# A change to a kernel

A Trainium2 kernel in raw Bass. Each change is traced through the code before it is run; then its result is given, and at the end why.

## The inputs

From the reference program:

~~~python
D_MODEL = 1024
BATCH = 1
SEQ = 512
DEPTH = 1
SB_HEADS = 8
SB_HEAD_DIM = 64
SB_WIDTH = SB_HEADS * SB_HEAD_DIM
SB_BLOCK = 128
GDN_HEADS = 4
GDN_HEAD_DIM = 128
GDN_WIDTH = GDN_HEADS * GDN_HEAD_DIM
GDN_CONV = 4
GDN_CHUNK = 64
D_MIX = SB_WIDTH + GDN_WIDTH
D_IN = 3 * SB_WIDTH + 4 * GDN_WIDTH + 2 * GDN_HEADS
PEER_HEADS = 8
PEER_NKEYS = 128
PEER_EXPERTS = PEER_NKEYS * PEER_NKEYS
PEER_DKEY = 256
PEER_HALF = PEER_DKEY // 2
PEER_TOPK = 16
PEER_TOKEN_BLOCK = 128
EPS = 1e-6
kernel_name = 'hybrid_stickbreak_gdn_peer'
_drawn_inputs = setup_inputs
def setup_inputs(seed: int = 0) -> dict:
    key = jax.random.key(seed)
    ks = jax.random.split(key, 17)
    f32 = jnp.float32
    L = DEPTH
    def nrm(k, shape, scale):
        return jax.random.normal(k, shape, f32) * scale
    def gain(k, shape):
        return 1.0 + 0.02 * jax.random.normal(k, shape, f32)
    dt = jnp.exp(jax.random.uniform(ks[8], (L, GDN_HEADS), f32, math.log(1e-3), math.log(1e-1)))
    return {
        'x': jax.random.normal(ks[0], (BATCH, SEQ, D_MODEL), f32),
        'norm1_g': gain(ks[1], (L, D_MODEL)),
        'w_in': nrm(ks[2], (L, D_MODEL, D_IN), D_MODEL ** -0.5),
        'sb_q_norm_g': gain(ks[3], (L, SB_HEAD_DIM)),
        'sb_k_norm_g': gain(ks[4], (L, SB_HEAD_DIM)),
        'sb_out_norm_g': gain(ks[5], (L, SB_HEAD_DIM)),
        'gdn_conv_w': nrm(ks[6], (L, GDN_CONV, 3 * GDN_WIDTH), GDN_CONV ** -0.5),
        'gdn_a_log': jnp.log(jax.random.uniform(ks[7], (L, GDN_HEADS), f32, 1.0, 16.0)),
        'gdn_dt_bias': dt + jnp.log(-jnp.expm1(-dt)),
        'gdn_out_norm_g': gain(ks[9], (L, GDN_HEAD_DIM)),
        'w_out': nrm(ks[10], (L, D_MIX, D_MODEL), D_MIX ** -0.5),
        'norm2_g': gain(ks[11], (L, D_MODEL)),
        'peer_w_q': nrm(ks[12], (L, D_MODEL, PEER_HEADS * PEER_DKEY), D_MODEL ** -0.5),
        'peer_keys1': nrm(ks[13], (L, PEER_HEADS, PEER_NKEYS, PEER_HALF), PEER_HALF ** -0.5),
        'peer_keys2': nrm(ks[14], (L, PEER_HEADS, PEER_NKEYS, PEER_HALF), PEER_HALF ** -0.5),
        'peer_u': nrm(ks[15], (L, PEER_EXPERTS, D_MODEL), D_MODEL ** -0.5),
        'peer_v': nrm(ks[16], (L, PEER_EXPERTS, D_MODEL), PEER_TOPK ** -0.5),
    }
def setup_inputs(seed=0):
    import zlib
    import numpy as np
    out = dict(_drawn_inputs(seed))
    spreads = {}
    factors = {'sb_q_norm_g': 5.552,
     'sb_k_norm_g': 6.448,
     'sb_out_norm_g': 3.399,
     'gdn_out_norm_g': 15.256,
     'norm2_g': 13.034}
    for name, (base, spread) in spreads.items():
        noise = np.random.default_rng([zlib.crc32(name.encode()), seed]).standard_normal(out[name].shape)
        drawn = base * np.exp(spread * noise) if base else spread * noise
        out[name] = __import__('jax').numpy.asarray(drawn.astype(out[name].dtype))
    for name, factor in factors.items():
        out[name] = (out[name] * factor).astype(out[name].dtype)
    return out
~~~

## The kernel

This version passes the check below. Parts that the changes do not touch are left out, as marked.

~~~python
import math
from contextlib import ExitStack
import concourse.bass as bass
from concourse import mybir
ALU = mybir.AluOpType
ACT = mybir.ActivationFunctionType
AX = mybir.AxisListType
F32 = mybir.dt.float32
I32 = mybir.dt.int32
U32 = mybir.dt.uint32
P = 128
D = 1024
T = 512
NT = T // P
DC = D // P
SBH, SBD = 8, 64
SBW = SBH * SBD
GH, GD = 4, 128
# ... lines 19 to 23 left out
PH, NKEYS, HALF, TOPK = 8, 128, 128, 16
NS = 2 * PH
SEL = PH * TOPK
# ... lines 27 to 30 left out
GT = 2
NG = NT // GT
TG = GT * P
BLOCK_COL = {"gq": COL_GQ, "gk": COL_GQ + GW, "gv": COL_GQ + 2 * GW, "z": COL_Z,
             "sq": 0, "sk": SBW, "sv": 2 * SBW}
CHANNELS = ("gq", "gk", "gv")
BLOCKS = [["gk", "gq", "gv", "z", "sk", "sq", "sv"], ["sk", "sq", "sv", "gk", "gq", "gv", "z"]]
WCOLS = 256
NBLK = 2 * len(BLOCKS[0])
NUNIT = 2 * NBLK
WRING = [3, 2]
AT_ONCE = [4, 2, 1, 1]
def step_heads(t, i):
    n = AT_ONCE[t]
    return [i % 2 + 2 * (hh + n * (i // 2)) for hh in range(n)]
# ... lines 46 to 51 stand in the diff
CHOSEN = {(i - 1) * SEL + CHOOSE_AT + CHOOSE_EVERY * h: (i, h) for i in range(1, NT) for h in range(PH)}
CHOSEN.update({n: (0, h) for h, n in enumerate([0, 1] + [24 + CHOOSE_EVERY * h for h in range(PH - 2)])})
PARTS = 3
PART_AT = {n + part: (i, h, part) for n, (i, h) in CHOSEN.items() for part in range(PARTS)}
SOFT = {n + 2: (i * PH + h) // UH for n, (i, h) in CHOSEN.items() if h % UH == UH - 1}
def spread(main, extra):
    out, j = [], 0
    for i, m in enumerate(main):
        out.append(m)
# ... lines 61 to 64 left out
def unit(g, u):
    b, k = divmod(u, 2)
    return BLOCKS[g][b // 2], b % 2, k
def unit_of(g, name, part, k):
    return 4 * BLOCKS[g].index(name) + 2 * part + k
def inverse(t):
# ... lines 71 to 88 stand in the diff
def first_group():
    after = {0: [("ga", 0, 0)], 1: [("silu", 0, 0), ("ga", 0, 1)], 4: [("silu", 0, 3), ("sqr", 0, 0)],
# ... lines 91 to 98 stand in the diff
        at.append(("proj", 0, u))
        at += after[u] if u in after else [("silu", 0, u - 1)] if 1 <= u <= 12 else []
    chains = []
# ... lines 102 to 112 stand in the diff
    return out + route(1)
def second_group():
    out = [("ht", 1, i) for i in range(DC)]
    norms = {3: ("sn", 2, 1), 5: ("sback", 2, 1), 6: ("sback", 3, 1), 7: ("sn", 2, 0), 9: ("sback", 2, 0), 10: ("sback", 3, 0)}
    for u in range(12):
# ... lines 118 to 131 stand in the diff
DELTA = 140
LEVELS = DELTA + 8
RECUR = LEVELS + 4 * NL
MIXED = RECUR + 20
END = MIXED + 14
def delta_places():
    a, b = GT, GT + 1
    out = [(DELTA, ("bc", a, 0)), (DELTA + 1, ("bc", b, 0)), (DELTA + 2, ("kk", a, 0)), (DELTA + 3, ("kk", b, 0)),
           (DELTA + 4, ("qk", a, 0)), (DELTA + 5, ("qk", b, 0)), (DELTA + 6, ("mv", a, 0)), (DELTA + 7, ("mk", a, 0))]
# ... lines 141 to 143 left out
    out += [(n, ("nw", a, 0)), (n + 2, ("vn", a, 0)), (n + 4, ("os", a, 0)), (n + 5, ("mv", b, 0)), (n + 5, ("mk", b, 0)),
            (n + 6, ("on", a, 0)), (n + 8, ("nw", b, 0)), (n + 9, ("mix", a, 0)), (n + 10, ("vn", b, 0)), (n + 11, ("mix", a, 1)),
            (n + 12, ("os", b, 0)), (n + 14, ("on", b, 0))]
    n = MIXED
    return out + [(n, ("wo", a, 0)), (n + 2, ("add", a, 0)), (n + 4, ("wo", a, 1)), (n + 6, ("add", a, 1)), (n + 6, ("mix", b, 0)),
                  (n + 7, ("mix", b, 1)), (n + 8, ("wo", b, 0)), (n + 10, ("add", b, 0)), (n + 12, ("wo", b, 1)), (n + 14, ("add", b, 1))]
def places():
    at = {}
    steps = second_group()
    at.setdefault(SCALE_AT, []).append(("xsc", 1, 0))
    total, done = sum(c for _, c in steps), 0.0
    for step, c in steps:
        at.setdefault(BEGIN + int(done / total * (DELTA - BEGIN)), []).append(step)
        done += c
    for n, step in delta_places():
        at.setdefault(n, []).append(step)
    at.setdefault(END + 1, []).append(("n2", 2, 0))
    for j, step in enumerate(route(2)):
        at.setdefault(END + 9 + 3 * j, []).append(step)
    at.setdefault(2 * SEL + 64, []).append(("n2", 3, 0))
    for j, step in enumerate(route(3)):
        at.setdefault(2 * SEL + 86 + 2 * j, []).append(step)
    return at
def banks_of(step, turn):
    kind, t, i = step
    a, b = [(4, 5), (6, 7), (0, 1), (2, 3)][t]
    if kind in ("bc", "os") or kind == "y" and 1 <= i < NL - 1:
        return [a, b]
    if kind in ("kk", "x", "mk", "nw"):
        return [a]
    if kind in ("qk", "y", "mv", "vn"):
        return [b]
    if kind == "z":
        return [(STICKS.index((t, i)) % 3) + (0 if t < GT else 1)]
    if kind == "o":
        return [3 if t < GT else 0]
    if kind in ("mix", "wo") and t < GT:
        return [(a, b)[i]]
    if kind in ("h2T", "q", "s"):
        return [turn % 4]
    if kind in ("mix", "wo") or kind == "sback" and t >= GT:
        return [2 + turn % 2]
    if kind in ("ht", "proj", "ss", "sback") or kind == "ga" and i != 1:
        return [turn % 4 if t == 0 or kind == "sback" else 2 + turn % 2]
    return []
def layer_kernel(nc, x, norm1_g, w_in, w_ab, sb_q_norm_g, sb_k_norm_g, sb_out_norm_g, gdn_conv_w, gdn_a_log,
# ... lines 190 to 194 left out
    u_d, v_d = peer_u[0], peer_v[0]
    BEFORE, AT = first_group(), places()
    ORDER = BEFORE + [step for n in sorted(AT) for step in AT[n]]
    USE, filled_so_far, turn = {}, [0] * 8, 0
    for step in ORDER:
# ... lines 200 to 203 left out
        turn += len(got) == 1 and step[0] not in ("kk", "x", "mk", "nw", "qk", "y", "mv", "vn", "z", "o")
    BEFORE_USES = {b: max(n for step, (bb, n) in USE.items() if bb == b) for b in (4, 5, 6, 7)}
    UNITS_DONE = [step for step in ORDER if step[0] == "proj" and unit(step[1], step[2])[0] in CHANNELS]
    NORMED = [step for step in ORDER if step[0] == "sn"]
    with ExitStack() as ctx:
        def sb(name, shape, dt=F32):
            return ctx.enter_context(nc.sbuf_tensor(name, shape, dt))
        def sem(name):
            return ctx.enter_context(nc.semaphore(name))
# ... lines 213 to 222 left out
        xs = at(0, NT, D)
# ... lines 224 to 227 left out
        swap = at(202.5, P)
# ... lines 229 to 231 left out
        rs_k, rq, rq2, brs, lnrs = (at(188 + 0.0625 * i, NT, GH) for i in range(5))
        xsc, xss = at(188.375, NT), at(188.5625, NT)
# ... lines 234 to 244 left out
        stage = {"sk": [at(142.25, GT, SBW), at(174, GT, SBW)], "sq": [at(146.25, GT, SBW), at(178, GT, SBW)]}
        squares = [at(150.25, GT, SBW), at(182, GT, SBW)]
# ... lines 247 to 260 left out
        osb_sq = [at(8, SBW), at(12, SBW), at(182, GT, SBW)]
        mixT = [at(k, DC, P) for k in (8, 12, 118, 118)]
        h2 = at(102, D)
        w_out_s = [[at(48 + 4 * c, D) for c in range(DC)], [at(k, D) for k in (194.5, 198.5, 178, 110, 114, 162, 166, 170)]]
        w_q_s = [[at(16 + 8 * c if c < 4 else 138 + 8 * (c - 4), NS * HALF) for c in range(DC)],
# ... lines 266 to 271 stand in the diff
        eid = [at(89 + 0.5 * i, SEL).bitcast(U32) for i in range(2)]
        gates = [at(90 + 0.5 * i, SEL) for i in range(2)]
        dots, gel, wt = (at(91 + 0.5 * i, SEL) for i in range(3))
        eidT = [at(92.5 + 0.125 * i, UK).bitcast(U32) for i in range(2 * PH // UH)]
        wT = at(93.5, UK)
# ... lines 277 to 299 left out
        quarter = st[:, 3, 32 - NQ:]
        ab = sb("ab", [P, NT, 2 * GH])
        gt = sb("gt", [P, 10, NT, GH])
        g_, beta, ngc, egc, nbe, ekd, etot, gt1, gt2, gt3 = (gt[:, i] for i in range(10))
        psum = ctx.enter_context(nc.psum_tensor("psum", [P, 8, 512], F32))
        bank = [psum[:, i] for i in range(8)]
# ... lines 306 to 311 stand in the diff
        bank_read = [sem(f"bank{b}_read") for b in range(8)]
        s = {n: sem(n) for n in (
            "ident_rdy", "consts", "g1_in", "par_in", "wab_in", "wout_in", "wq_in", "keys_in", "g2_in",
            "xss_rdy", "diag_rdy", "conv_done", "silu_done", "gsq_rdy", "rs_rdy", "gate_dve", "gate_act",
            "sq_rdy", "snorm", "qd_rdy", "decT_add", "dec_rdy", "s_rdy", "on_rdy", "osq_rdy", "osn_rdy",
            "l_rdy", "sp_rdy", "r_ps",
            "h2_rdy", "h2p_rdy", "picked", "best_rdy", "e_out", "eid_rdy", "eidT_rdy", "u_free", "v_free",
            "dots_rdy", "gel_rdy", "z_clear", "z_rdy", "y_out", "stored")}
        def filled(kind, t, i=0, slot=0):
            b, n = USE[kind, t, i, slot]
            return bank_full[b], n
        def read(kind, t, i=0, slot=0):
            b, n = USE[kind, t, i, slot]
            return bank_read[b], n
        def bank_for(kind, t, i=0, slot=0):
            return bank[USE[kind, t, i, slot][0]]
        def heads(v):
            return v.rearrange("p (h i) -> p h i", h=GH)
        def half_of(v, lv, second):
            return v.rearrange("p (n two z) -> p n two z", two=2, z=1 << lv)[:, :, second]
        def halves_of(v, lv, second):
# ... lines 333 to 338 stand in the diff
        pars = [(cwc[:], gdn_conv_w),
                (abc[:, 0:GH], gdn_a_log[0].partition_broadcast(P)),
                (abc[:, GH:2 * GH], gdn_dt_bias[0].partition_broadcast(P)),
                (ggc[:], gdn_out_norm_g[0].rearrange("(p o) -> p o", o=1))]
        for k, g in enumerate((sb_q_norm_g, sb_k_norm_g, sb_out_norm_g)):
            for half in range(2):
                pars.append((sgc[half * SBD:(half + 1) * SBD, k:k + 1], g[0].rearrange("(p o) -> p o", o=1)))
        block = ctx.enter_context(nc.Block())
        @block.sync
        def _(sp):
            def w_block(g, b):
                block_ = BLOCK_COL[BLOCKS[g][b // 2]] // WCOLS + b % 2
                slot = b % WRING[g]
                if b >= WRING[g]:
                    sp.wait_ge(*filled("proj", g, 2 * (b - WRING[g]) + 1))
                sp.dma_start(wbuf[g][slot], w_in[block_]).then_inc(w_block_in[g][slot], 16)
            for t in range(GT):
                sp.dma_start(xs[:, t], x_d[:, t]).then_inc(x_in[t], 16)
# ... lines 357 to 371 left out
            sp.wait_ge(*filled("proj", 0, NUNIT - 1))
            sp.wait_ge(*filled("sback", 1, 0))
            for c in range(DC):
                sp.dma_start(w_q_s[0][c], w_q_d[:, c]).then_inc(s["wq_in"], 16)
            sp.wait_ge(*filled("os", 0))
# ... lines 377 to 380 left out
            sp.wait_ge(*filled("wo", 1, 1))
            for t in range(GT, NT):
                sp.dma_start(xs[:, t], x_d[:, t]).then_inc(x_in[t], 16)
# ... lines 384 to 386 left out
            sp.wait_ge(*filled("ss", 1, 1))
            sp.dma_start(w_out_s[1][2], w_out_d[:, 2]).then_inc(s["wout_in"], 16)
            for t in range(GT, NT):
# ... lines 390 to 393 left out
            sp.wait_ge(*filled("mk", 3))
# ... lines 395 to 397 left out
            sp.wait_ge(*filled("os", 3))
            for c in (0, 1):
                sp.dma_start(w_out_s[1][c], w_out_d[:, c]).then_inc(s["wout_in"], 16)
            sp.wait_ge(*read("os", 3, 0, 1))
            sp.wait_ge(s["on_rdy"], NT)
            for c in (0, 1, 2, 6):
                sp.dma_start(w_q_s[1][c], w_q_d[:, c]).then_inc(s["wq_in"], 16)
            sp.wait_ge(*filled("mix", 3, 1))
            sp.dma_start(keysT, keys_t[0].rearrange("a d n -> d a n")).then_inc(s["keys_in"], 16)
            sp.wait_ge(*filled("wo", 3, 1))
            for c in (3, 4, 5, 7):
                sp.dma_start(w_q_s[1][c], w_q_d[:, c]).then_inc(s["wq_in"], 16)
            for i in range(NT):
                sp.wait_ge(s["y_out"], i + 1)
                for q in range(NQ):
                    sp.dma_start(out_d[q * UK:(q + 1) * UK, i], xs[q::NQ, i]).then_inc(s["stored"], 16)
            sp.wait_ge(s["stored"], 16 * NQ * NT)
        @block.gpsimd
        def _(pool):
            pool.memset(ones[:], 1.0)
            pool.drain()
            def tri(dst, src, op, base, cm, step, fill):
                return pool.affine_select(out=dst, in_=src, compare_op=op, fill=fill, base=base,
                                          pattern=[[step, P]], channel_multiplier=cm)
# ... lines 422 to 433 left out
            pool.affine_select(out=quarter, in_=ones[:, 0:NQ], compare_op=ALU.is_ge, fill=0.0, base=0,
                               pattern=[[-UK, NQ]], channel_multiplier=1)
# ... lines 436 to 446 left out
            pool.affine_select(out=quarter, in_=quarter, compare_op=ALU.is_ge, fill=0.0, base=UK - 1,
                               pattern=[[UK, NQ]], channel_multiplier=-1)
            pool.tensor_copy(swap.rearrange("p (r q) -> p r q", q=NQ), ident[:].rearrange("p (q r) -> p r q", q=NQ))
# ... lines 450 to 453 left out
            def gather_u(i, c):
                n = i * SEL + c
                if c % TOPK == 0:
                    pool.wait_ge(s["eid_rdy"], i * PH + c // TOPK + 1)
                if n >= UB:
                    pool.wait_ge(s["u_free"], n - UB + 1)
                pool.indirect_dma_start(u_row[n % UB], None, u_d, bass.IndirectOffsetOnAxis(ap=eid[i % 2][:, c:c + 1], axis=0)
                                        ).then_inc(u_in[n % UB], 16)
            def gather_v(k, j):
                n = k * UK + j
# ... lines 464 to 486 stand in the diff
                b, n = USE[kind, t, i, slot]
                if n > 1:
                    pe.wait_ge(bank_read[b], n - 1)
                return bank[b]
            def project(g, u):
                name, part, k = unit(g, u)
                slot, b = u // 2 % WRING[g], u // 2
                ps = claim("proj", g, u)
# ... lines 495 to 497 left out
                for dc in range(DC):
                    if u == 0:
                        pe.wait_ge(*read("ht", g, dc))
# ... lines 501 to 504 left out
                mm.then_inc(filled("proj", g, u)[0], 1)
            def gate_steps(g, i):
                if i == 0:
                    ps = claim("ga", g, 0)
                    pe.wait_ge(s["wab_in"], 16)
                    for dc in range(DC):
                        pe.wait_ge(*read("ht", g, dc))
# ... lines 512 to 515 left out
                    mm.then_inc(filled("ga", g, 0)[0], 1)
                elif i == 2:
                    ps = claim("ga", g, 2)
# ... lines 519 to 524 left out
                    pe.matmul(ps[:, 2 * n:3 * n], ones[:], gall, start=True, stop=True).then_inc(filled("ga", g, 2)[0], 1)
            def attention(kind, t, i):
                n, w = STICKS.index((t, i)), AT_ONCE[t] * P
                width = (t + 1) * w
                g = t // GT
                if kind == "z":
                    ps = claim("z", t, i)
                    if i == 0:
                        pe.wait_ge(s["consts"], 1)
                        for tt in range(g * GT, t + 1):
                            pe.wait_ge(*read("sback", tt, 1))
                        pe.wait_ge(*read("sback", t, 0))
                    pe.matmul(ps[:, t * w:width], ident[:], sb_mask.unsqueeze(1).to_broadcast([P, AT_ONCE[t], P]),
                              start=True, stop=False, skip_group_check=True)
                    for kb in range(t + 1):
                        for hh, h in enumerate(step_heads(t, i)):
                            r = slice((h % 2) * SBD, (h % 2 + 1) * SBD)
                            mm = pe.matmul(ps[:, kb * w + hh * P:kb * w + (hh + 1) * P],
                                           skT[kb // GT][r, h // 2, kb % GT * P:(kb % GT + 1) * P],
                                           sqT[g][r, h // 2, t % GT * P:(t % GT + 1) * P],
                                           start=False, stop=False, skip_group_check=True)
# ... lines 546 to 555 left out
                else:
                    ps = claim("o", t, i)
                    if i == 0:
                        for u in range(unit_of(g, "sv", 0, 0), unit_of(g, "sv", 1, 1) + 1):
                            pe.wait_ge(*read("proj", g, u))
# ... lines 561 to 566 left out
            def delta(kind, t, i):
# ... lines 568 to 571 left out
                if kind == "bc":
# ... lines 573 to 576 left out
                    mm.then_inc(filled("bc", t)[0], 1)
                    for h in range(GH):
                        mm = pe.matmul(b[:, cols[h]], brs[:, t, h:h + 1].to_broadcast([P, P]), ident[:], start=True, stop=True)
                    mm.then_inc(filled("bc", t, 0, 1)[0], 1)
                elif kind == "kk":
                    a = claim("kk", t)
                    pe.wait_ge(*read("bc", t, 0, 1))
# ... lines 584 to 621 left out
                elif kind in ("mk", "mv"):
                    ps = claim(kind, t)
                    src, units = (gkT, 4) if kind == "mk" else (gvT, 12)
# ... lines 625 to 628 left out
                elif kind == "nw":
                    a = claim("nw", t)
                    pe.wait_ge(*read("mk", t))
# ... lines 632 to 634 left out
                    mm.then_inc(filled("nw", t)[0], 1)
                elif kind == "vn":
                    b = claim("vn", t)
                    pe.wait_ge(*read("mv", t))
                    pe.wait_ge(*read("nw", t))
# ... lines 640 to 643 left out
                    mm.then_inc(filled("vn", t)[0], 1)
                elif kind == "os":
                    a, b = claim("os", t), claim("os", t, 0, 1)
                    pe.wait_ge(*read("vn", t))
# ... lines 648 to 651 left out
                    mm.then_inc(filled("os", t)[0], 1)
                    for h in range(GH):
                        mm = pe.matmul(b[:, cols[h]], kd[t][:, h], nv[t][:, h], start=True, stop=True)
                    mm.then_inc(filled("os", t, 0, 1)[0], 1)
            def step_(kind, t, i):
                if kind == "ht":
                    ps = claim("ht", t, i)
                    pe.wait_ge(s["diag_rdy"], t + 1)
                    for k in range(GT):
                        mm = pe.matmul(ps[:, k * P:(k + 1) * P], xs[:, GT * t + k, i * P:(i + 1) * P], diag[t][:, k], start=True, stop=True)
                    mm.then_inc(filled("ht", t, i)[0], 1)
                elif kind == "proj":
                    project(t, i)
                elif kind == "ga":
                    gate_steps(t, i)
                elif kind == "ss":
                    ps = claim("ss", t, i)
                    pe.wait_ge(s["gsq_rdy"], 2 * t + i + 1)
                    for k in range(GT):
                        for h in range(GH):
                            mm = pe.matmul(ps[:, k * GH + h:k * GH + h + 1], gsq[t][:, h, k * P:(k + 1) * P], ones[:, 0:1],
                                           start=True, stop=True)
# ... lines 674 to 680 stand in the diff
                    mm.then_inc(filled("sback", t, i)[0], 1)
                elif kind in ("z", "r", "o"):
                    attention(kind, t, i)
                elif kind == "mix":
                    ps = claim("mix", t, i)
                    if i == 0:
# ... lines 687 to 692 left out
                    mm.then_inc(filled("mix", t, i)[0], 1)
                elif kind == "wo":
                    ps = claim("wo", t, i)
                    for a in range(2):
                        pe.wait_ge(*read("mix", t, a))
# ... lines 698 to 701 left out
                    mm.then_inc(filled("wo", t, i)[0], 1)
# ... lines 703 to 719 left out
                elif kind == "s":
                    ps = claim("s", t, i)
                    pe.wait_ge(*read("q", t, i))
                    pe.wait_ge(s["keys_in"], 16 * (t // GT + 1))
                    for j in range(4 * i, 4 * i + 4):
                        mm = pe.matmul(ps[:, j % 4 * NKEYS:(j % 4 + 1) * NKEYS], qs[t % 2][:, j], keysT[:, j], start=True, stop=True)
# ... lines 726 to 744 stand in the diff
                    for jj in range(j, j + NQ):
# ... lines 746 to 768 stand in the diff
                tiles = of(g)
                if i == 1:
                    act.wait_ge(s["par_in"], 16 * len(pars))
                    act.preload_act_table_set("natural_log_exp_and_others")
                    if g == 0:
                        act.activation(ea, abc[:, 0:GH], ACT.Exp)
                    act.wait_ge(s["gate_dve"], 3 * g + 1)
                    act.activation(gt2[:, tiles], gt2[:, tiles], ACT.Exp)
                    act.activation(gt3[:, tiles], ab[:, tiles, GH:], ACT.Exp, scale=-1.0)
                    act.drain()
                    act.activation(gt2[:, tiles], gt2[:, tiles], ACT.Ln, bias=1.0).then_inc(s["gate_act"], 1)
                elif i == 2:
                    act.wait_ge(*filled("ga", g, 2))
                    act.preload_act_table_set("natural_log_exp_and_others")
                    sums = bank_for("ga", g, 2)[:, 0:3 * GT * GH].rearrange("p (a t h) -> p a t h", a=3, t=GT)
                    act.mul(ngc[:, tiles], sums[:, 0], -1.0)
                    act.activation(egc[:, tiles], sums[:, 0], ACT.Exp)
                    act.activation(ekd[:, tiles], sums[:, 1], ACT.Exp)
                    act.activation(etot[:, tiles], sums[:, 2], ACT.Exp).then_inc(read("ga", g, 2)[0], 1)
                    act.wait_ge(s["rs_rdy"], 2 * g + 1)
                    act.activation(lnrs[:, tiles], rs_k[:, tiles], ACT.Ln).then_inc(s["gate_act"], 1)
            def projected(g, u):
                name, part, k = unit(g, u)
                ps = bank_for("proj", g, u)[:, 0:TG]
                act.wait_ge(*filled("proj", g, u))
                if name in CHANNELS:
                    n = UNITS_DONE.index(("proj", g, u))
# ... lines 796 to 800 left out
                else:
                    dst = sv[g] if name == "sv" else stage[name][g]
                    ins = act.copy(dst[:, k, part * WCOLS:(part + 1) * WCOLS], ps)
                ins.then_inc(read("proj", g, u)[0], 1)
            def silu(g, u):
                name, part, k = unit(g, u)
                n = UNITS_DONE.index(("proj", g, u))
# ... lines 808 to 810 left out
            def attention(kind, t, i):
                n, g = STICKS.index((t, i)), t // GT
# ... lines 813 to 825 left out
                elif kind == "r":
                    act.wait_ge(s["r_ps"], n + 1)
                    if n >= 2:
                        act.wait_ge(*filled("o", *STICKS[n - 2]))
                    act.activation(wts[g][n % 2][:, 0:width], bank_for("z", t, i)[:, 0:width], ACT.Exp).then_inc(read("z", t, i)[0], 1)
                else:
                    hs, n = step_heads(t, i), AT_ONCE[t]
                    act.wait_ge(*filled("o", t, i))
                    act.copy(osb[g][:, t % GT].rearrange("p (h d) -> p h d", d=SBD)[:, hs[0]:hs[-1] + 1:2],
                             bank_for("o", t, i)[:, 0:n * SBD].rearrange("p (h d) -> p h d", d=SBD)).then_inc(read("o", t, i)[0], 1)
            def step_(kind, t, i):
                g = t // GT
                if kind == "xsc" and t == 0:
                    act.wait_ge(x_in[1], 16)
                    act.activation(junk[0][1], xs[:, 1], ACT.Square, accum_out=xss[:, 1:2]).then_inc(s["xss_rdy"], 1)
                elif kind == "ht":
                    if t == 0 and i == 0:
                        act.wait_ge(s["g1_in"], 16)
                    act.wait_ge(*filled("ht", t, i))
                    act.activation(hT[t][:, i], bank_for("ht", t, i)[:, 0:TG], ACT.Copy, scale=g1c[:, i:i + 1]).then_inc(read("ht", t, i)[0], 1)
                elif kind == "proj":
                    projected(t, i)
                elif kind == "silu":
                    silu(t, i)
                elif kind == "ga":
                    gate_steps(t, i)
                elif kind == "sqr":
                    act.drain()
                    if i:
                        act.wait_ge(*filled("ss", t, 0))
                    act.activation(gsq[t], (gqT if i else gkT)[t], ACT.Square).then_inc(s["gsq_rdy"], 1)
                elif kind == "sn":
                    n = NORMED.index(("sn", t, i))
# ... lines 859 to 865 stand in the diff
                                   scale=sgc[:, i:i + 1]).then_inc(read("sback", t, i)[0], 1)
                elif kind in ("z", "r", "o"):
                    attention(kind, t, i)
                elif kind == "bc":
                    act.wait_ge(*filled("bc", t))
# ... lines 871 to 873 left out
                    act.activation(qdT[t], heads(bank_for("bc", t)), ACT.Exp).then_inc(s["qd_rdy"], 1)
                    act.wait_ge(*read("bc", t))
# ... lines 876 to 878 left out
                elif kind == "mk":
                    act.wait_ge(s["gate_dve"], 3 * g + 3)
                    act.wait_ge(*filled("mk", t))
                    ps = heads(bank_for("mk", t))
# ... lines 883 to 885 left out
                    ins.then_inc(read("mk", t)[0], 1)
# ... lines 887 to 892 left out
                elif kind in ("nw", "vn"):
                    act.wait_ge(*filled(kind, t))
                    act.copy((nwT if kind == "nw" else nv)[t], heads(bank_for(kind, t))).then_inc(read(kind, t)[0], 1)
                elif kind == "os":
                    act.wait_ge(*filled("os", t))
                    if t == 3:
                        act.wait_ge(s["on_rdy"], 3)
                    act.activation(og_sq[t], bank_for("os", t), ACT.Square)
                    act.copy(og[g][:, t % GT], bank_for("os", t)).then_inc(read("os", t)[0], 1)
                elif kind == "osn":
                    act.drain()
                    act.activation(osb_sq[t], osb[g] if t >= GT else osb[g][:, t], ACT.Square).then_inc(s["osq_rdy"], 1)
                elif kind == "mix":
                    act.wait_ge(*filled("mix", t, i))
                    if t == 3 and i == 0:
                        act.wait_ge(*filled("wo", 2, 1))
                    gain = ggc[:] if i else sgc[:, 2:3]
                    act.activation(mixT[t][:, 4 * i:4 * i + 4], heads(bank_for("mix", t, i)), ACT.Copy, scale=gain
                                   ).then_inc(read("mix", t, i)[0], 1)
# ... lines 912 to 926 left out
            def soft(k):
                v = gates[k * UK // SEL % 2][:, k * UK % SEL:k * UK % SEL + UK]
                act.wait_ge(s["best_rdy"], k + 1)
                act.activation(v, v, ACT.Exp).then_inc(s["e_out"], 1)
            def finish(i):
                act.wait_ge(s["v_free"], SEL * (i + 1))
                for half in range(2):
                    ins = act.copy(xs[:, i, half * 512:(half + 1) * 512], bank[6 + half])
                ins.then_inc(s["y_out"], 1)
            def load_h2(i):
                act.wait_ge(s["h2_rdy"], i + 1)
                if i:
                    act.wait_ge(s["u_free"], i * SEL)
                else:
                    for b in (4, 5):
                        act.wait_ge(bank_read[b], BEFORE_USES[b])
                for half in range(2):
                    ins = act.copy(bank[4 + half], h2[:, half * 512:(half + 1) * 512])
                ins.then_inc(s["h2p_rdy"], 1)
            def gelu(k):
                c = slice(k % (SEL // UK) * UK, (k % (SEL // UK) + 1) * UK)
                act.wait_ge(s["dots_rdy"], k + 1)
                act.activation(gel[:, c], dots[:, c], ACT.Gelu).then_inc(s["gel_rdy"], 1)
            for step in BEFORE:
                step_(*step)
            for n in range(NT * SEL + 1):
                i, c = divmod(n, SEL)
                if i and c == 0 and i < NT:
                    load_h2(i)
# ... lines 956 to 962 stand in the diff
                for step in AT.get(n, []):
                    step_(*step)
            finish(NT - 1)
        @block.vector
        def _(dve):
            def rsqrt(dst, v, n, add):
                t = st[:, 2, 0:dst.shape[-1]]
                w = st[:, 1, 0:dst.shape[-1]]
                dve.tensor_scalar(w, v, n, add, ALU.mult, ALU.add)
# ... lines 972 to 974 left out
                dve.tensor_scalar(dst.bitcast(I32), dst.bitcast(I32), -1.0, float(0x5F3759DF), ALU.mult, ALU.add)
                dve.drain()
                for _ in range(3):
# ... lines 978 to 981 left out
                    dve.scalar_tensor_tensor(dst, t, 1.5, dst, ALU.add, ALU.mult)
                    dve.drain()
            def scale_x(g):
                n = GT * g
                for k in range(GT if g else 1):
                    dve.wait_ge(x_in[n + k], 16)
                    dve.tensor_tensor_reduce(junk[g][k], xs[:, n + k], xs[:, n + k], 1.0, 0.0, ALU.mult, ALU.add,
# ... lines 989 to 995 left out
                else:
                    for i in range(2):
                        dve.wait_ge(*filled("mix", 1, i))
# ... lines 999 to 1001 left out
            def conv_unit(g, u):
                name, part, k = unit(g, u)
                n = UNITS_DONE.index(("proj", g, u))
                ch = CHANNELS.index(name) * GH + 2 * part + k
# ... lines 1006 to 1009 left out
                dve.wait_ge(*read("proj", g, u))
# ... lines 1011 to 1017 left out
                for j in range(1, CONV):
                    dve.drain()
                    ins = dve.scalar_tensor_tensor(c, r[:, j:j + TG], w[:, j:j + 1], c, ALU.mult, ALU.add)
                ins.then_inc(s["conv_done"], 1)
            def gate_steps(g, i):
                tiles = of(g)
                if i == 0:
                    dve.wait_ge(*filled("ga", g, 0))
                    dve.wait_ge(s["par_in"], 16 * len(pars))
                    ps = bank_for("ga", g, 0)[:, 0:GT * 2 * GH].rearrange("p (t c) -> p t c", t=GT)
                    dve.tensor_copy(ab[:, tiles], ps).then_inc(read("ga", g, 0)[0], 1)
# ... lines 1029 to 1031 left out
                    dve.scalar_tensor_tensor(gt2[:, tiles], gt1[:, tiles], -1.0, gt1[:, tiles], ALU.mult, ALU.min).then_inc(s["gate_dve"], 1)
# ... lines 1033 to 1054 left out
            def lengths(g, i):
                n = GT * GH
                dve.wait_ge(*filled("ss", g, i))
                dve.drain()
                dve.tensor_copy(st[:, 3, 0:n], bank_for("ss", g, i)[:, 0:n]).then_inc(read("ss", g, i)[0], 1)
# ... lines 1060 to 1068 left out
            def norm_heads(v, sq, extra):
                if len(v.shape) == 3:
                    v, sq = (a.rearrange("p t (h d) -> p (t h) d", d=SBD) for a in (v, sq))
                else:
                    v, sq = (a.rearrange("p (h d) -> p h d", d=SBD) for a in (v, sq))
                n = v.shape[1]
                ss, rs = st[:, 3, 0:n], st[:, 0, 0:n]
                dve.drain()
                dve.tensor_reduce(ss, sq, AX.X, ALU.add)
                dve.drain()
                rsqrt(rs, ss, 1.0 / SBD, EPS)
                if extra != 1.0:
                    dve.tensor_scalar(rs, rs, extra, None, ALU.mult)
                    dve.drain()
                return dve.tensor_tensor(v, v, rs.unsqueeze(2).to_broadcast([P, n, SBD]), ALU.mult)
            def attention(t, i):
# ... lines 1085 to 1090 left out
                dve.scalar_tensor_tensor(sp_[g][n % 2][:, 0:width], z, 0.0, e, ALU.max, ALU.add).then_inc(s["sp_rdy"], 1)
            def delta(kind, t, i):
# ... lines 1093 to 1095 left out
                if kind == "bc":
                    dve.wait_ge(s["qd_rdy"], t + 1)
                    dve.drain()
                    dve.tensor_tensor(decT[t], heads(bank_for("bc", t)), causal_add[:].unsqueeze(1).to_broadcast([P, GH, P]), ALU.add
                                      ).then_inc(read("bc", t)[0], 1)
                    dve.wait_ge(s["silu_done"], 12 * g + 4)
                    dve.wait_ge(*filled("bc", t, 0, 1))
                    dve.tensor_tensor(kbT[t], gkT[g][:, :, tile_], heads(bank_for("bc", t, 0, 1)), ALU.mult
                                      ).then_inc(read("bc", t, 0, 1)[0], 1)
# ... lines 1105 to 1144 left out
                elif kind == "os":
                    dve.wait_ge(*filled("os", t, 0, 1))
# ... lines 1147 to 1149 left out
                    dve.tensor_tensor(S, S, heads(bank_for("os", t, 0, 1)), ALU.add).then_inc(read("os", t, 0, 1)[0], 1)
                    dve.drain()
                    dve.engine_nop().then_inc(s["s_rdy"], 1)
                elif kind == "on":
                    ss, rs = st[:, 3, 0:GH], st[:, 0, 0:GH]
                    dve.wait_ge(*read("os", t))
                    dve.wait_ge(s["rs_rdy"], 2 * g + 2)
                    for u in range(unit_of(g, "z", 0, 0), unit_of(g, "z", 1, 1) + 1):
                        dve.wait_ge(*read("proj", g, u))
                    dve.drain()
                    dve.tensor_reduce(ss, heads(og_sq[t]), AX.X, ALU.add)
                    dve.drain()
                    dve.tensor_tensor(ss, ss, rq2[:, t], ALU.mult)
                    dve.drain()
                    rsqrt(rs, ss, 1.0 / GD, EPS)
# ... lines 1165 to 1171 left out
            def norm2(t):
                xt = xs[:, t]
# ... lines 1174 to 1179 left out
                dve.tensor_tensor_reduce(h2, xt, xt, 1.0, 0.0, ALU.mult, ALU.add, st[:, 3, 0:1])
# ... lines 1181 to 1183 left out
            def step_(kind, t, i):
                g = t // GT
                if kind == "xsc":
                    scale_x(t)
                elif kind == "proj" and unit(t, i)[0] in CHANNELS:
                    conv_unit(t, i)
                elif kind == "ga":
                    gate_steps(t, i)
                elif kind == "ss":
# ... lines 1193 to 1200 stand in the diff
                    norm_heads(osb[g] if t >= GT else osb[g][:, t], osb_sq[t], 1.0).then_inc(s["osn_rdy"], 1)
                elif kind == "add":
                    dve.wait_ge(*filled("wo", t, i))
                    xv = xs[:, t, i * 512:(i + 1) * 512]
                    dve.tensor_tensor(xv, xv, bank_for("wo", t, i), ALU.add).then_inc(read("wo", t, i)[0], 1)
                elif kind == "n2":
# ... lines 1207 to 1210 left out
                elif kind in ("bc", "kk", "qk", "x", "y", "os", "on"):
# ... lines 1212 to 1234 left out
            def choose_best(t, h):
# ... lines 1236 to 1238 left out
                dve.tensor_tensor(cand.rearrange("p (a b) -> p a b", a=TOPK), top[:, 0].unsqueeze(2).to_broadcast([P, TOPK, TOPK]),
                                  top[:, 1].unsqueeze(1).to_broadcast([P, TOPK, TOPK]), ALU.add)
# ... lines 1241 to 1246 left out
            def choose_rows(t, h):
# ... lines 1248 to 1259 left out
                dve.tensor_reduce(id1, eq1, AX.X, ALU.add)
                dve.tensor_reduce(id2, eq2, AX.X, ALU.add)
                dve.drain()
                dve.scalar_tensor_tensor(into_id[:, c], id1, float(NKEYS), id2, ALU.mult, ALU.add).then_inc(s["eid_rdy"], 1)
                if h % UH == UH - 1:
                    k = (t * PH + h) // UH
                    if k >= 2 * PH // UH:
                        dve.wait_ge(s["v_free"], (k - 2 * PH // UH + 1) * UK)
# ... lines 1268 to 1276 left out
            def weigh(k):
# ... lines 1278 to 1290 left out
                if k >= 2:
                    dve.wait_ge(s["v_free"], (k - 1) * UK)
# ... lines 1293 to 1303 left out
            for n in range(NT * SEL):
# ... lines 1305 to 1307 left out
                dve.wait_ge(u_in[n % UB], 16 * (n // UB + 1))
                dve.tensor_tensor_reduce(u_row[n % UB], u_row[n % UB], h2p, 1.0, 0.0, ALU.mult, ALU.add,
                                         dots[:, c:c + 1]).then_inc(s["u_free"], 1)
# ... lines 1311 to 1321 left out
def kernel(**inputs):
# ... lines 1323 to 1336 left out
    for name in ("x", "norm1_g", "w_in", "w_ab", "sb_q_norm_g", "sb_k_norm_g", "sb_out_norm_g", "gdn_conv_w", "gdn_a_log",
# ... lines 1338 to 1340 left out
        args.append(nc.dram_tensor(f"in_{name}", v.shape, _mybir.dt.from_np(v.dtype), kind="ExternalInput").ap())
# ... lines 1342 to 1345 left out
~~~

## The check

Each version is built for the chip and then run in the instruction-level simulator with its race detector on. The run must end, and the outputs must be finite and agree with the reference within bounds. A version can fail by a data race, a semaphore race, a deadlock, NaN or inf, wrong values, a read of memory that it has not written, or a refusal by the build. The simulator fills memory that was never written with NaN and refuses most reads of bytes that still belong to an earlier tile.

## Change 1, to the kernel above

~~~diff
--- before.py
+++ after.py
@@ -46,6 +46,7 @@
 UH = 2
 UK = UH * TOPK
 NQ = P // UK
+LAG = UK + 4
 UNITS = NT * PH // UH
 ZG, ZW = 36, 32
 CHOOSE_AT, CHOOSE_EVERY = SEL - 15, 14
@@ -71,18 +72,15 @@
     return [("bc", t, 0), ("kk", t, 0)] + [(kind, t, lv) for lv in range(NL) for kind in ("x", "y")]
 def recur(t):
     return [("nw", t, 0), ("vn", t, 0), ("os", t, 0), ("on", t, 0)]
-def stick(tiles):
+def stick(tiles, ahead):
     steps = [(t, i) for t in tiles for i in range(SBH // AT_ONCE[t])]
     out = []
-    for k in range(len(steps) + 2):
-        if k < len(steps):
-            out.append(("z",) + steps[k])
-        if 1 <= k <= len(steps):
-            out.append(("r",) + steps[k - 1])
-        if k >= 2:
-            out.append(("o",) + steps[k - 2])
+    for k in range(len(steps) + ahead + 1):
+        for kind, behind in (("z", 0), ("r", ahead), ("o", ahead + 1), ("sp", 1)):
+            if 0 <= k - behind < len(steps):
+                out.append((kind,) + steps[k - behind])
     return out
-STICKS = [step[1:] for tiles in ([0, 1], [2, 3]) for step in stick(tiles) if step[0] == "z"]
+STICKS = [step[1:] for tiles in ([0, 1], [2, 3]) for step in stick(tiles, 2) if step[0] == "z"]
 def route(t):
     return [("h2T", t, 0), ("h2T", t, 1), ("q", t, 0), ("q", t, 1), ("s", t, 0), ("q", t, 2), ("s", t, 1),
             ("q", t, 3), ("s", t, 2), ("s", t, 3)]
@@ -91,8 +89,8 @@
              5: [("ss", 0, 0), ("silu", 0, 4), ("ga", 0, 2)], 8: [("silu", 0, 7), ("sqr", 0, 1)],
              9: [("ss", 0, 1), ("silu", 0, 8)],
              10: [("silu", 0, 9), ("qk", 0, 0), ("qk", 1, 0)], 13: [("mv", 0, 0)], 14: [("mv", 1, 0), ("mk", 0, 0)],
-             15: [("mk", 1, 0)], 19: [("sn", 0, 1)], 20: [("sback", 0, 1)],
-             21: [("sback", 1, 1)], 23: [("sn", 0, 0)], 24: [("sback", 0, 0)], 25: [("sback", 1, 0)]}
+             15: [("mk", 1, 0)], 18: [("sn", 0, 1)], 19: [("sn", 1, 1)], 20: [("sback", 0, 1)],
+             21: [("sback", 1, 1)], 22: [("sn", 0, 0)], 23: [("sn", 1, 0)], 24: [("sback", 0, 0)], 25: [("sback", 1, 0)]}
     head, late = [], []
     for u in range(NUNIT):
         at = head if u <= 5 else late
@@ -102,11 +100,11 @@
     for a, b in zip(inverse(0), inverse(1)):
         chains += [a, b]
     out = [("xsc", 0, 0)] + [("ht", 0, i) for i in range(DC)] + head + spread(late, chains)
-    out += [("z", 0, 0), ("z", 0, 1), ("nw", 0, 0), ("r", 0, 0), ("vn", 0, 0), ("r", 0, 1), ("o", 0, 0), ("os", 0, 0),
+    out += [("z", 0, 0), ("z", 0, 1), ("nw", 0, 0), ("sp", 0, 0), ("r", 0, 0), ("vn", 0, 0), ("sp", 0, 1), ("r", 0, 1), ("o", 0, 0), ("os", 0, 0),
             ("o", 0, 1), ("on", 0, 0), ("osn", 0, 0), ("z", 1, 0), ("z", 1, 1), ("nw", 1, 0), ("mix", 0, 1),
-            ("r", 1, 0), ("vn", 1, 0), ("mix", 0, 0), ("r", 1, 1), ("o", 1, 0), ("wo", 0, 0), ("z", 1, 2), ("o", 1, 1),
-            ("add", 0, 0), ("wo", 0, 1), ("r", 1, 2), ("add", 0, 1), ("n2", 0, 0), ("z", 1, 3), ("os", 1, 0), ("o", 1, 2),
-            ("r", 1, 3)]
+            ("sp", 1, 0), ("r", 1, 0), ("vn", 1, 0), ("mix", 0, 0), ("sp", 1, 1), ("r", 1, 1), ("o", 1, 0), ("wo", 0, 0), ("z", 1, 2), ("o", 1, 1),
+            ("add", 0, 0), ("wo", 0, 1), ("sp", 1, 2), ("r", 1, 2), ("add", 0, 1), ("n2", 0, 0), ("z", 1, 3), ("os", 1, 0), ("o", 1, 2),
+            ("sp", 1, 3), ("r", 1, 3)]
     out += route(0)[:2] + [("o", 1, 3), ("on", 1, 0), ("osn", 1, 0), ("q", 0, 0), ("mix", 1, 1), ("mix", 1, 0), ("s", 0, 0),
                            ("wo", 1, 0), ("choose", 0, 0), ("wo", 1, 1), ("add", 1, 0), ("add", 1, 1), ("n2", 1, 0),
                            ("q", 0, 1), ("s", 0, 1), ("q", 0, 2), ("s", 0, 2), ("q", 0, 3), ("s", 0, 3)]
@@ -118,14 +116,14 @@
         out.append(("proj", 1, u))
         if u in norms:
             out.append(norms[u])
-    out += stick([2, 3]) + [("osn", 2, 0), ("ga", 1, 0)]
+    out += stick([2, 3], 2) + [("osn", 2, 0), ("ga", 1, 0)]
     for u in range(12, NUNIT):
         out.append(("proj", 1, u))
         if 13 <= u <= 24:
             out.append(("silu", 1, u - 1))
         out += {13: [("ga", 1, 1)], 16: [("sqr", 1, 0)], 17: [("ss", 1, 0)], 18: [("ga", 1, 2)], 20: [("sqr", 1, 1)],
                 21: [("ss", 1, 1)]}.get(u, [])
-    cost = {"ht": 0.4, "proj": 1.5, "silu": 0.0, "ga": 0.5, "sqr": 0.0, "ss": 0.7, "x": 0.8, "y": 0.8, "add": 0.8, "sn": 0.9, "sback": 0.6, "o": 0.5, "bc": 1.2,
+    cost = {"ht": 0.4, "proj": 1.5, "silu": 0.0, "sp": 0.5, "r": 0.5, "ga": 0.5, "sqr": 0.0, "ss": 0.7, "x": 0.8, "y": 0.8, "add": 0.8, "sn": 0.9, "sback": 0.6, "o": 0.5, "bc": 1.2,
             "kk": 0.8, "qk": 0.8, "mk": 0.6, "mv": 0.6, "nw": 0.8, "os": 1.2, "on": 1.2, "mix": 0.6, "wo": 2.0}
     return [(step, cost.get(step[0], 1.0)) for step in out]
 SCALE_AT, BEGIN = 18, 20
@@ -266,6 +264,7 @@
                  [at(138 + 8 * c, NS * HALF) for c in range(DC)]]
         keysT = at(130, NS, NKEYS)
         UB, VB = 8, 8
+        TAIL = NT * SEL - UK
         v_row = [at(16 + 4 * i, D) for i in range(VB)]
         u_row = [at(48 + 4 * i, D) for i in range(UB)]
         zrows = [at(80, UK * ZG), at(84.5, UK * ZG)]
@@ -306,6 +305,7 @@
         h2p = psum[:, 4:6].rearrange("p a b -> p (a b)")
         u_in = [sem(f"u_in{i}") for i in range(UB)]
         v_in = [sem(f"v_in{i}") for i in range(VB)]
+        tail_in = [sem(f"tail_in{i}") for i in range(UB)]
         w_block_in = [[sem(f"w{g}{i}_in") for i in range(WRING[g])] for g in range(NG)]
         x_in = [sem(f"x{t}_in") for t in range(NT)]
         bank_full = [sem(f"bank{b}_full") for b in range(8)]
@@ -333,6 +333,14 @@
             return v.rearrange("p h (n two z) -> p (h n) two z", two=2, z=1 << lv)[:, :, second]
         def of(g):
             return slice(g * GT, (g + 1) * GT)
+        def v_place(n):
+            m = n - TAIL
+            if m < 0:
+                return v_row[n % VB], v_in[n % VB], n // VB + 1, n - VB + 1
+            s_, turn_ = m % (VB + UB), m // (VB + UB)
+            if s_ < VB:
+                return v_row[s_], v_in[s_], TAIL // VB + turn_ + 1, n - (VB + UB if turn_ else VB) + 1
+            return u_row[s_ - VB], tail_in[s_ - VB], turn_ + 1, n - VB - UB + 1
         def unit_rows(j):
             group, place = j % NQ, j // NQ
             return group, place, group * (UK // NQ) + place
@@ -464,23 +472,25 @@
                 at_ = unit_rows(j)[2]
                 if j == 0:
                     pool.wait_ge(s["eidT_rdy"], k + 1)
-                if n >= VB:
-                    pool.wait_ge(s["v_free"], n - VB + 1)
-                pool.indirect_dma_start(v_row[n % VB], None, v_d,
+                row, landed, _, free = v_place(n)
+                if free > 0:
+                    pool.wait_ge(s["v_free"], free)
+                if n == TAIL + VB:
+                    pool.wait_ge(s["u_free"], NT * SEL)
+                pool.indirect_dma_start(row, None, v_d,
                                         bass.IndirectOffsetOnAxis(ap=eidT[k % (2 * PH // UH)][:, at_:at_ + 1], axis=0)
-                                        ).then_inc(v_in[n % VB], 16)
+                                        ).then_inc(landed, 16)
             pool.wait_ge(*filled("wo", 1, 1))
-            for n in range(NT * SEL + UK):
-                k, j = divmod(n, UK)
+            for n in range(NT * SEL + LAG):
                 if n < NT * SEL:
                     gather_u(*divmod(n, SEL))
                 if n == UK // 2:
                     pool.memset(zrows[0], 0.0)
                     pool.memset(zrows[1], 0.0).then_inc(s["z_clear"], 1)
-                if k == 1 and j == 0:
+                if n == LAG:
                     pool.wait_ge(*filled("q", 1, 3))
-                if k >= 1:
-                    gather_v(k - 1, j)
+                if n >= LAG:
+                    gather_v(*divmod(n - LAG, UK))
         @block.tensor
         def _(pe):
             def claim(kind, t, i=0, slot=0):
@@ -674,7 +684,7 @@
                     mm.then_inc(filled("ss", t, i)[0], 1)
                 elif kind == "sback":
                     ps = claim("sback", t, i)
-                    pe.wait_ge(s["snorm"], NORMED.index(("sn", t // GT * GT, i)) + 1)
+                    pe.wait_ge(s["snorm"], NORMED.index(("sn", min(t, GT), i)) + 1)
                     for c in range(SBH // 2):
                         mm = pe.transpose(ps[:, c * P:(c + 1) * P], stage["sk" if i else "sq"][t // GT][:, t % GT, c * P:(c + 1) * P],
                                           ident[:])
@@ -726,19 +736,18 @@
                     mm.then_inc(filled("s", t, i)[0], 1)
                 elif kind in ("bc", "kk", "qk", "x", "y", "mk", "mv", "nw", "vn", "os"):
                     delta(kind, t, i)
+            def load_y(i):
+                if i:
+                    pe.wait_ge(s["y_out"], i)
+                else:
+                    for b in (6, 7):
+                        pe.wait_ge(bank_read[b], BEFORE_USES[b])
+                for half in range(2):
+                    pe.wait_ge(*read("wo", i, half))
+                    pe.matmul(bank[6 + half], swap, xs[:, i, half * 512:(half + 1) * 512], start=True,
+                              stop=False, skip_group_check=True)
             def rows(k, j):
-                i = k * UK // SEL
                 if j == 0:
-                    if k % (SEL // UK) == 0:
-                        if i:
-                            pe.wait_ge(s["y_out"], i)
-                        else:
-                            for b in (6, 7):
-                                pe.wait_ge(bank_read[b], BEFORE_USES[b])
-                        for half in range(2):
-                            pe.wait_ge(*read("wo", i, half))
-                            pe.matmul(bank[6 + half], swap, xs[:, i, half * 512:(half + 1) * 512], start=True,
-                                      stop=False, skip_group_check=True)
                     pe.wait_ge(s["z_rdy"], k + 1)
                 last = k % (SEL // UK) == SEL // UK - 1 and j + NQ == UK
                 for half in range(2):
@@ -746,23 +755,27 @@
                         n = k * UK + jj
                         group, place, at_ = unit_rows(jj)
                         z0 = at_ * ZG - place * (ZG - ZW)
+                        row, landed, times, _ = v_place(n)
                         if half == 0:
-                            pe.wait_ge(v_in[n % VB], 16 * (n // VB + 1))
+                            pe.wait_ge(landed, 16 * times)
                         mm = pe.matmul(bank[6 + half][group * UK:(group + 1) * UK],
                                        zrows[k % 2][:, z0:z0 + ZW],
-                                       v_row[n % VB][:, half * 512:(half + 1) * 512],
+                                       row[:, half * 512:(half + 1) * 512],
                                        start=False, stop=last, skip_group_check=True)
                         if half:
                             mm.then_inc(s["v_free"], 1)
             pe.wait_ge(s["ident_rdy"], 1)
             for step in BEFORE:
                 step_(*step)
-            for n in range(NT * SEL + UK):
+            for n in range(NT * SEL + LAG):
+                i, c = divmod(n - LAG - 2, SEL)
+                if c == 0 and 0 <= i < NT:
+                    load_y(i)
                 for step in AT.get(n, []):
                     step_(*step)
-                k, j = divmod(n, UK)
-                if k >= 1 and j % NQ == NQ - 1:
-                    rows(k - 1, j - NQ + 1)
+                k, j = divmod(n - LAG, UK)
+                if k >= 0 and j % NQ == NQ - 1:
+                    rows(k, j - NQ + 1)
         @block.scalar
         def _(act):
             def gate_steps(g, i):
@@ -859,7 +872,11 @@
                     if n:
                         act.wait_ge(s["snorm"], n)
                     act.drain()
-                    act.activation(squares[g], stage["sk" if i else "sq"][g], ACT.Square).then_inc(s["sq_rdy"], 1)
+                    rows_of = stage["sk" if i else "sq"][g]
+                    if g:
+                        act.activation(squares[g], rows_of, ACT.Square).then_inc(s["sq_rdy"], 1)
+                    else:
+                        act.activation(squares[g][:, t], rows_of[:, t], ACT.Square).then_inc(s["sq_rdy"], 1)
                 elif kind == "sback":
                     act.wait_ge(*filled("sback", t, i))
                     act.activation((skT if i else sqT)[g][:, :, t % GT * P:(t % GT + 1) * P], heads(bank_for("sback", t, i)), ACT.Copy,
@@ -956,7 +973,7 @@
                 if n and n % UK == 0:
                     gelu(n // UK - 1)
                     act.preload_act_table_set("natural_log_exp_and_others")
-                if i and c == UK:
+                if i and c == LAG:
                     finish(i - 1)
                 if n in SOFT:
                     soft(SOFT[n])
@@ -1193,8 +1210,11 @@
                     lengths(t, i)
                 elif kind == "sn":
                     dve.wait_ge(s["sq_rdy"], NORMED.index(("sn", t, i)) + 1)
-                    norm_heads(stage["sk" if i else "sq"][g], squares[g], 1.0 if i else SBD ** -0.5).then_inc(s["snorm"], 1)
-                elif kind == "r":
+                    v, sq = stage["sk" if i else "sq"][g], squares[g]
+                    if g == 0:
+                        v, sq = v[:, t], sq[:, t]
+                    norm_heads(v, sq, 1.0 if i else SBD ** -0.5).then_inc(s["snorm"], 1)
+                elif kind == "sp":
                     attention(t, i)
                 elif kind == "osn":
                     dve.wait_ge(s["osq_rdy"], t + 1)
~~~

### Trace

1. The diff, hunk by hunk.
 - `LAG = UK + 4` = 36.
 - `stick(tiles, ahead)` adds an "sp" step and puts r two behind z and o three behind.
 - `first_group`: four "sn" steps instead of two, and "sp" before each "r".
 - `second_group`: `stick([2, 3], 2)` and two cost entries.
 - `TAIL` = 480; eight semaphores `tail_in`; `v_place`.
 - Pool: `gather_v` through `v_place`, lag 36, and a `u_free` wait.
 - PE: the `sback` wait index; `load_y` split from `rows`; rows read `v_place`.
 - Act: "sn" squares one tile when g is 0; `finish` at c == 36.
 - DVE: "sn" per tile when g is 0; `attention` now hangs on "sp".

2. `LAG` on Pool. The loop runs n = 0..547. `gather_v(*divmod(n - LAG, UK))` starts at n = 36 with (0,0) and ends at 547 with 511, giving (15,31). `pool.wait_ge(*filled("q", 1, 3))` moves to n == 36, the same trip as the first v gather and ahead of it. Those bytes (16 KiB up, `w_q_s[0]`) are therefore still guarded.

3. `v_place` by hand.
 - n = 479: slot 7, times 479//8+1 = 60, free 472.
 - n = 480: m = 0, slot 0, times 60+0+1 = 61, free 473. Slot 0 was last used by n = 472, whose release is count 473.
 - n = 488: m = 8, `u_row[0]`, `tail_in[0]`, times 1, free 473.
 - n = 496: m = 16, `v_row[0]`, times 62, free 496-16+1 = 481. The previous user 480 releases at 481.
 - n = 504: `u_row[0]`, times 2, free 489. The previous user is 488.
 - n = 511: `u_row[7]`, free 496. The previous user is 495.
 Each place has its own semaphore. The second gather on it is issued only after PE has waited for the first, so no two DMAs in flight share one. The Trainium skill warns against exactly that sharing, and it does not occur.

4. Can a v row land in `u_row` while the DVE still uses it? The DVE writes `u_row` in `tensor_tensor_reduce(...).then_inc(s["u_free"], 1)`. At n == 488 Pool waits `u_free` >= 512, so every dot has completed, and 489..511 follow on the same issuing queue. Could this wait hang? `gather_v` 488 is issued at trip 524, after all 512 `gather_u`. Dot 511 needs no v row past those that PE can already consume. `weigh(14)`'s wait is `v_free` >= 13*32 = 416, and that row was gathered at trip 451. It closes.

5. Groups of four in `rows`. Row j+3 needs free (n+3)-7 = n-4, at or below what the preceding group released. Landed waits stand on half 0 for all four, and `v_free` is attached to the half 1 matmuls, which complete in order. No cycle.

6. `load_y` timing. divmod(n-38, 128) has c == 0 with i = 0..3 at n = 38, 166, 294, 422; negative i is excluded. The first `rows` call for k = 4i is at n-36 = 128i+3, so n = 39, 167, 295, 423, one trip after its load. The last `rows` of the earlier tile is n = 35+128i = 163, 291, 419, before the load. The `start=True` clear of banks 6 and 7 thus falls between tiles. Cross-engine order: `finish(i-1)` runs at Act n = 164, waits `v_free` 128 (PE n = 163), and increments `y_out`, which PE waits for at 166. Act needs nothing of PE after 163 there. `xs` is protected by `read("wo", i, half)`; tile 2 is added by about n = 210, ahead of 294. The i = 0 branch keeps `BEFORE_USES` for 6 and 7.

7. Other `v_free` waiters. `choose_rows` for k = 8 (i=2, h=1) stands near n = 257 and waits 32, and k = 15 near 469 waits 256. Rows released by then are about n-36. `weigh(k)` waits (k-1)*32; its last row is gathered at 32(k-1)-1+36 = 32k+3, before unit k's dots finish. The larger lag does not turn any of these into a cycle.

8. "sn" in group 0. The sk block is index 4, so units 16..19 with k = u%2 the tile: tile 0 from 16 and 18, tile 1 from 17 and 19. sn(0,1) stands after 18, sn(1,1) after 19. sq: tile 0 from 20 and 22, tile 1 from 21 and 23; sn at 22 and 23. Every column is copied before its square, and `act.drain()` stands between. `NORMED` becomes (0,1),(1,1),(0,0),(1,0),(2,1),(2,0). `min(t, GT)` gives 0, 1, 2, 2, all present; sback(1,0) waits `snorm` 4.

9. Shapes in step 8: `v[:, t]` is two-dimensional, so `norm_heads` takes its else branch, n = 8, and the broadcast is [P,8,64]. Entries 0..7 of `st[:, 3]` stay clear of `quarter` (28..31). `squares[0]` and `stage` are later overlaid by `w_q_s[0]`. The load waits `filled("sback", 1, 0)`, which now follows all four norms. No exposed read.

10. `stick` with ahead 2. Trip k issues z[k], r[k-2], o[k-3], sp[k-1]. z takes three banks, so z[k] claims the bank of z[k-3], whose release is by r[k-3], issued in trip k-1. That is enough, and PE's part of r[k-3] lies before z[k], so no cycle. sp(n) is at trip n+1 and r(n) at n+2, so `sp_rdy` comes in time. `wts[g][n%2]`: r(n) waits `filled("o", n-2)`, issued in trip n+1. `STICKS` keeps its z order. `banks_of` returns [] for "sp", so turns are unchanged. In the first group sp stands exactly where the DVE acted on r.

11. Is `sp_[g][n % 2]` still safe? Formerly Act z(n) came after Act r(n-2), which waits `r_ps` n-1, so sp(n) through `l_rdy` would have been ordered after PE's r(n-2) even without its own wait. Now Act z(n) precedes Act r(n-2) in trip n. Then sp(n) at trip n+1 needs an explicit `r_ps` wait on the DVE, and Act's log buffer needs an explicit `sp_rdy` wait. Both would stand in the omitted DVE lines 1085-1090 and Act lines 813-825. If they are there, neither can hang: PE r(n-2) is at trip n, sp(n-2) at n-1. The printed lines neither show a missing wait nor prove one.

12. Semaphores: eight more than before, roughly a hundred in total, against the 256 on the core, of which some are reserved. No new SBUF bytes. The tail matmul operand `u_row` is SBUF fp32 of the same shape as `v_row`. Costs only shift group 1 steps between n = 20 and 139, in one common order for all engines, still before `DELTA`.

13. Weighing. No printed line yields a certain fault. The riskiest new access is the v gather into `u_row`, closed by `pool.wait_ge(s["u_free"], NT * SEL)`. The remaining doubt is step 11: a data race on `sp_` or the log buffer, should a wait have been left to transitivity. The forecast is a pass, with a data race as the likeliest alternative.

Verdict before the run: it passes the check (chance of passing: 75 in 100).

### Result

The version passed the check. It also gave the right result on a Trainium2 chip.

## Why change 1 passed

A near version deadlocked:

~~~text
DeadlockException: Deadlock detected!
simulate(): machine quiescent with 13 timeline(s) still parked — deadlock:
  Core 0: PE waits for ACT, ACT waits for PE.
  Core 0: PE is stuck at I-6858 (EventSemaphore, just before kernel.py:747): y_out (Sem191) is 0 and must be >= 1. ACT I-9417 (TensorCopy, kernel.py:951) would add 1, but comes 1 instruction after I-9416, where ACT is stuck; 3 more instructions would add to it.
  Core 0: ACT is stuck at I-9416 (TensorCopy, kernel.py:951): v_free (Sem186) is 124 and must be >= 128. PE I-6894 (Matmult, kernel.py:761) would add 1, but comes 27 instructions after I-6858, where PE is stuck; 387 more instructions would add to it.
  Core 0: PL is stuck at
~~~

From that version to this one:

~~~diff
--- before.py
+++ after.py
@@ -769,6 +769,6 @@
                 step_(*step)
             for n in range(NT * SEL + LAG):
-                i, c = divmod(n - LAG + 2, SEL)
-                if c == 0 and i < NT:
+                i, c = divmod(n - LAG - 2, SEL)
+                if c == 0 and 0 <= i < NT:
                     load_y(i)
                 for step in AT.get(n, []):
~~~

The easiest place to break was the reload of banks 6 and 7 between tiles. PE's `load_y(i)` waits `pe.wait_ge(s["y_out"], i)`. Act's `finish`, called for the tile before, raises `y_out` only after `act.wait_ge(s["v_free"], SEL * (i + 1))`, where `i` is that earlier tile: 128 for tile 0. PE itself raises `v_free`, so all of a tile's `rows` must precede the next `load_y` in PE's program.

In the passing version, `divmod(n - LAG - 2, SEL)` puts `load_y(1)` at n = 166. The last group of tile 0, `rows(3, 28)`, is at n = 163, and tile 1's first group is at n = 167.

The near version used `n - LAG + 2`, which puts `load_y(1)` at n = 162. The last group issued by then is at n = 159, for rows 120 to 123, so 124 are released. The message shows that state: `v_free` "is 124 and must be >= 128", and `y_out` "is 0 and must be >= 1". The remaining increments agree: 1 + 387 = 388 = 512 - 124.

The deciding rule comes from the code and the message: a wait must not precede, on its own engine, the increments on which the awaited increment depends.

The trace in hindsight. Step 6 decided it: load at n = 166, last rows at 163, `finish` at 164, next rows at 167. Those figures recount correctly and cover exactly what the near version broke. Step 13 names the v gather into `u_row` as riskiest. Its waits do close it, though the near run failed at step 6's place. Step 11 rested on left-out lines (the `r_ps` and `sp_rdy` waits). The pass settles it for the simulator: no race was reported. On the chip only a right result is known. Step 12's semaphore total was an estimate, and the build accepted it.

To carry over. When an accumulator reload is moved within a lagged loop, compute the trip of the old tile's last release, the reload and the new tile's first use on the same engine, and check that the reload falls between them in that engine's program order.
